# A change to a kernel

A Trainium2 kernel in Tile. Each change is traced through the code before it is run; then its result is given, and at the end why.

## The inputs

From the reference program:

~~~python
D_MODEL = 1024
BATCH = 1
SEQ = 1024
DEPTH = 1
HEAD_DIM = 64
BLOCK = 128
A_Q_HEADS = 16
A_KV_HEADS = 2
A_GROUP = A_Q_HEADS // A_KV_HEADS
A_WINDOW = 128
B_PATTERNS = ((128, 1), (512, 4), (2048, 16))
B_HEADS_PER_GROUP = 8
B_HEADS = B_HEADS_PER_GROUP * len(B_PATTERNS)
A_Q_W = A_Q_HEADS * HEAD_DIM
A_KV_W = A_KV_HEADS * HEAD_DIM
B_W = B_HEADS * HEAD_DIM
B_OUT_W = B_HEADS_PER_GROUP * HEAD_DIM
IN_W = A_Q_W + 2 * A_KV_W + 3 * B_W + 2 * D_MODEL
D_FF = -(-8 * D_MODEL // (3 * 256)) * 256
ROPE_THETA = 10000.0
LN_EPS = 1e-5
DEEPNORM_ALPHA = (2 * DEPTH) ** 0.25
DEEPNORM_BETA = (8 * DEPTH) ** -0.25
NEG_INF = -1e30
kernel_name = "hybrid_swa_sink_dilated_gated_deepnorm_adaln"
_drawn_inputs = setup_inputs
def setup_inputs(seed: int = 0) -> dict:
    key = jax.random.key(seed)
    ks = jax.random.split(key, 20)
    f32 = jnp.float32
    nrm = lambda k, shape, scale: jax.random.normal(k, shape, f32) * scale
    x = jax.random.normal(ks[0], (BATCH, SEQ, D_MODEL), f32)
    c = jax.random.normal(ks[1], (BATCH, D_MODEL), f32)
    offset = jax.random.randint(ks[2], (BATCH, 1), 0, 1024, dtype=jnp.int32)
    positions = offset + jnp.arange(SEQ, dtype=jnp.int32)[None, :]
    return {
        "x": x,
        "c": c,
        "positions": positions,
        "w_ada": nrm(ks[3], (DEPTH, D_MODEL, 6 * D_MODEL), 0.1 * D_MODEL ** -0.5),
        "b_ada": nrm(ks[4], (DEPTH, 6 * D_MODEL), 0.01),
        "w_in": nrm(ks[5], (DEPTH, D_MODEL, IN_W), D_MODEL ** -0.5),
        "sinks": nrm(ks[6], (DEPTH, A_Q_HEADS), 1.0),
        "w_branch_a": nrm(ks[7], (DEPTH, A_Q_W, D_MODEL), A_Q_W ** -0.5),
        "w_branch_b": nrm(ks[8], (DEPTH, B_OUT_W, D_MODEL), B_OUT_W ** -0.5),
        "w_o": nrm(ks[9], (DEPTH, D_MODEL, D_MODEL), DEEPNORM_BETA * D_MODEL ** -0.5),
        "ln1_g": 1.0 + nrm(ks[10], (DEPTH, D_MODEL), 0.02),
        "ln1_b": nrm(ks[11], (DEPTH, D_MODEL), 0.02),
        "w_gate_up": nrm(ks[12], (DEPTH, D_MODEL, 2 * D_FF), D_MODEL ** -0.5),
        "w_down": nrm(ks[13], (DEPTH, D_FF, D_MODEL), DEEPNORM_BETA * D_FF ** -0.5),
        "ln2_g": 1.0 + nrm(ks[14], (DEPTH, D_MODEL), 0.02),
        "ln2_b": nrm(ks[15], (DEPTH, D_MODEL), 0.02),
    }
def setup_inputs(seed=0):
    import zlib
    import numpy as np
    out = dict(_drawn_inputs(seed))
    spreads = {}
    factors = {'b_ada': 7.675,
     'sinks': 8.0,
     'ln1_g': 2.804,
     'ln1_b': 2.72,
     'ln2_g': 2.873,
     'ln2_b': 2.865}
    for name, (base, spread) in spreads.items():
        noise = np.random.default_rng([zlib.crc32(name.encode()), seed]).standard_normal(out[name].shape)
        drawn = base * np.exp(spread * noise) if base else spread * noise
        out[name] = __import__('jax').numpy.asarray(drawn.astype(out[name].dtype))
    for name, factor in factors.items():
        out[name] = (out[name] * factor).astype(out[name].dtype)
    return out
~~~

## The kernel

This version passes the check below. Parts that the changes do not touch are left out, as marked.

~~~python
import math
from contextlib import ExitStack
import numpy as np
import concourse.bass as bass
import concourse.tile as tile
from concourse import mybir
from concourse._compat import with_exitstack
F32 = mybir.dt.float32
F32R = mybir.dt.float32r
I32 = mybir.dt.int32
AF = mybir.ActivationFunctionType
OP = mybir.AluOpType
PSUM = bass.MemoryType.PSUM
DRAM = bass.MemoryType.DRAM
P = 128
T = 1024
D = 1024
KC = D // P
HD = 64
NB = T // P
TH = T // 2
A_PAIRS = 8
B_PAIRS = 4
B_DIL = (1, 4, 16)
D_FF = 2816
NF = D_FF // P
# ... lines 27 to 34 left out
class Weights:
# ... lines 36 to 39 left out
    def add(self, src, kh, scale=None, dest=None):
        self.jobs.append((src, kh, scale, dest))
    def send(self):
        while self.sent < min(len(self.jobs) if self.limit is None else self.limit, len(self.done) + self.ahead):
# ... lines 44 to 52 left out
    def step(self):
# ... lines 54 to 58 left out
        _, kh, _, dest = self.jobs[i]
        raw = self.raws.pop(i)
        if dest is None:
            hi, lo = [self.pool.tile([P, 512], F32R, name=s, tag=s, bufs=4) for s in ("w_hi", "w_lo")]
        else:
            hi, lo = dest()
        self.nc.scalar.activation(hi, raw, AF.Copy)
        self.nc.vector.tensor_tensor(lo, raw, hi, op=OP.subtract)
        self.done.append((hi, lo, kh))
        self.send()
    def prepare(self, pieces):
        while len(self.done) < min(self.used + pieces, len(self.jobs)):
# ... lines 71 to 80 left out
class Pairs:
    def __init__(self, nc, pool, wpool, source):
        self.nc, self.pool, self.wpool, self.source = nc, pool, wpool, source
        self.raws, self.sums, self.first, self.ready = {}, {}, {}, []
# ... lines 85 to 88 left out
    def first_load(self, p):
        self.first[p] = []
        for h in (H0, H1):
            raw = self.wpool.tile([P, TH], F32, name="w_raw", tag="w_raw", bufs=3)
            self.nc.sync.dma_start(raw, self.source(p, 0)[:, h])
            self.first[p].append(raw)
    def add(self, p, step, own=None):
# ... lines 96 to 100 left out
        elif step == 1:
            tt(self.sums[p][1], self.sums[p][0], r1[:, H0], op=OP.subtract)
        elif step == 2:
# ... lines 104 to 106 left out
    def weights(self, p, i):
        if self.first.get(p):
            return self.first[p].pop(0)
# ... lines 110 to 112 left out
    def split(self, p, i):
        hi, lo = [self.wpool.tile([P, 512], F32R, name=s, tag=s, bufs=4) for s in ("w_hi", "w_lo")]
        src = self.weights(p, i)
        self.nc.scalar.activation(hi, src, AF.Copy)
        self.nc.vector.tensor_tensor(lo, src, hi, op=OP.subtract)
        self.ready.append((hi, lo))
@with_exitstack
def decoder_layer(ctx: ExitStack, tc: tile.TileContext, I, out, dbg=None):
# ... lines 121 to 123 left out
    wpool = ctx.enter_context(tc.tile_pool(name="wpool", bufs=2))
    bigu = ctx.enter_context(tc.tile_pool(name="bigu", bufs=8))
# ... lines 126 to 134 left out
    def split(hi, lo, src):
        nc.scalar.activation(hi, src, AF.Copy)
        nc.vector.tensor_tensor(lo, src, hi, op=OP.subtract)
# ... lines 138 to 142 left out
    def wide(name, pool, parts=((0, 0), (0, 1), (1, 0), (1, 1))):
        ts = {(s, t, k): pool.tile([P, 4, TH], F32R, name=f"{name}{s}{t}{k}", tag="big")
              for t, k in parts for s in range(2)}
        return (lambda s, t, k: ts[s, t, k // 4][:, k % 4]), ts
    u, u_t = wide("u", bigu, ((1, 0), (0, 0), (0, 1), (1, 1)))
# ... lines 148 to 150 left out
    def mac(ps, w, m, first, last):
        nc.tensor.matmul(ps, w[0], m[0], start=first, stop=False)
        nc.tensor.matmul(ps, w[0], m[1], start=False, stop=False)
        nc.tensor.matmul(ps, w[1], m[0], start=False, stop=last)
    ws = Weights(nc, wpool)
    EARLY = 3
    early_gate_dc, lead_gate_dc = 3, 6
    def add_chunk(src, pieces, kh, scale=None, dest=None):
        for i in range(pieces):
            ws.add(src[:, i * 512:(i + 1) * 512], kh, scale, dest)
# ... lines 161 to 169 left out
    for x, _ in gate_pairs[:EARLY_PAIRS]:
# ... lines 171 to 174 left out
    late, pools = {}, {"bigu": bigu}
    def pair_dest(store, key, pool, name):
        def dest():
            if key not in store:
                store[key] = [pools[pool(key)].tile([P, 2, D], F32R, name=name, tag="big"), 0]
            hl, c = store[key]
            store[key][1] += 1
            return hl[:, 0, c * 512:(c + 1) * 512], hl[:, 1, c * 512:(c + 1) * 512]
        return dest
    for eh in range(2):
        for kp in range(4):
            add_chunk(I["w_o"][eh, kp], 2, 1, lambda eh=eh: gates[2][:, eh * 512:(eh + 1) * 512],
                      pair_dest(late, kp, lambda kp: "low", "o_hl") if eh else None)
# ... lines 188 to 208 left out
    h_d = dram.tile([NF, P, T], F32, name="h_d")
    hs_d = dram.tile([NF // 2, 4, P, TH], F32, name="hs_d")
    wt2_d = dram.tile([NF // 2, 4, P, TH], F32, name="wt2_d")
# ... lines 212 to 214 left out
    with tc.tile_pool(name="pro", bufs=2) as pro:
# ... lines 216 to 254 left out
        pc = [ps_t.tile([P, TH], F32, name="pt") for _ in range(2)]
# ... lines 256 to 292 left out
        def first_macs(j):
# ... lines 294 to 301 left out
            def low(e, k):
                mms(e, k, 0, 1)
            steps = [(high, x) for x in todo] + [(low, x) for x in todo]
# ... lines 305 to 309 left out
            hh, lh, hl = (0, 0), (1, 0), (0, 1)
            if j == 0:
                for e, t, x in ([(e, 0, hh) for e in range(3)] + [(0, 0, lh), (0, 0, hl), (3, 0, hh)]
                                + [(e, 0, x) for x in (lh, hl) for e in (1, 2)] + [(e, 1, hh) for e in range(NE)]
                                + [(e, 1, lh) for e in range(3)] + [(3, 0, lh), (3, 0, hl), (3, 1, lh)]
                                + [(e, 1, hl) for e in range(NE)]):
                    one(e, t, *x)
                return
            if j == 2:
                for es, x in ((range(NE), hh), (range(2), lh), (range(NE), hl), (range(2, NE), lh)):
# ... lines 320 to 324 left out
        def table_steps():
# ... lines 326 to 328 left out
            yield
            nc.scalar.activation(turn, ang, AF.Copy, scale=1.0 / (2.0 * math.pi), bias=ROUND)
            nc.scalar.activation(turn, turn, AF.Copy, bias=-ROUND)
            yield
            nc.vector.scalar_tensor_tensor(ang, turn, -TWO_PI[0], ang, op0=OP.mult, op1=OP.add)
            yield
            nc.vector.scalar_tensor_tensor(ang, turn, -TWO_PI[1], ang, op0=OP.mult, op1=OP.add)
            yield
            nc.vector.scalar_tensor_tensor(ang, turn, -TWO_PI[2], ang, op0=OP.mult, op1=OP.add)
            nc.vector.tensor_scalar(ang, ang, -PI_F, PI_F, op0=OP.max, op1=OP.min)
            yield
# ... lines 340 to 342 left out
            yield
        def early_high(j, part=None):
            if j not in early_w:
# ... lines 346 to 349 left out
                early[j] = [pool.tile([P, TH], F32, name=("pj", "s", "po", "pt")[j]) for _ in range(2)]
            c = slice(0, T) if part is None else HEAD[part]
            nc.scalar.activation(low_t["e", j][0][:, c], raw_t[j][:, c], AF.Copy)
        def early_low(j, part=None):
            c = slice(0, T) if part is None else HEAD[part]
            hi, lo = low_t["e", j]
            nc.vector.tensor_tensor(lo[:, c], raw_t[j][:, c], hi[:, c], op=OP.subtract)
# ... lines 357 to 408 left out
        for _ in tables:
# ... lines 410 to 414 left out
    def soon(n, fn):
        later.append([n, fn])
# ... lines 417 to 422 left out
    def flush():
        while later:
            tick()
    def gemm_u(ps, w, steps=(1, 5)):
        n = 0
        for t in range(2):
            for k in range(KC):
                mac(ps[t], w(k), (u(0, t, k), u(1, t, k)), k == 0, k == KC - 1)
                if k % 2:
# ... lines 432 to 434 left out
                    yield t if k == KC - 1 else None
    def project(e, evacuate):
        if e in early:
            ps = early.pop(e)
# ... lines 439 to 442 left out
        ps = [ps_pj.tile([P, TH], F32, name="pj") for _ in range(2)]
        for t in gemm_u(ps, w):
            if t is not None:
                evacuate(t, ps[t])
            yield
# ... lines 448 to 467 left out
    def q_stacks(e, r, box):
        def stack(res, h):
# ... lines 470 to 473 left out
            box.setdefault("q", []).append(q)
# ... lines 475 to 478 left out
    def k_stacks(e, r, box):
        def stack(res, h):
# ... lines 481 to 487 left out
            box.setdefault("kh", []).append(kh)
            box.setdefault("kl", []).append(kl)
# ... lines 490 to 507 left out
    def scores(un, qr):
# ... lines 509 to 512 left out
        pss = [ps_s.tile([P, 2, 2, P], F32, name="s") for _ in range(2)]
        blocks = [(i, 2 * qr + i, 0 if prev(2 * qr + i) else 1) for i in range(2)]
        for i, b, lo in blocks:
            for h in range(2):
                for n, ks in enumerate((khs, kls)):
                    nc.tensor.matmul(pss[h][:, i, lo:], box["q"][h][:, b * P:(b + 1) * P],
                                     ks[h][:, (b - 1 + lo) * P:(b + 1) * P], start=i == 0 and n == 0,
                                     stop=i == 1 and n == 1, skip_group_check=True)
        for h in range(2):
            for i, b, lo in blocks:
                nc.vector.tensor_tensor_reduce(
                    out=probs[:, h, i, lo:], in0=pss[h][:, i, lo:], in1=un["mask"][:, lo:], scale=-QS,
# ... lines 525 to 533 left out
    def slots_of(un, b0, b1):
        slots = []
        for b in range(b0, b1):
            if un["prev"](b):
                slots.append((b, b - 1))
            slots.append((b, b))
        return slots
    def turn_probs(un, qr):
        probs, half = un.pop(("probs", qr)), qr // 2
# ... lines 543 to 557 left out
    def weigh(un, half):
        slots = slots_of(un, 4 * half, 4 * half + 4)
        jobs, i = [], 0
        while i < len(slots):
            b, kb = slots[i]
            n = 2 if i + 1 < len(slots) and slots[i + 1][1] == kb else 1
            jobs.append((kb, i, n, (b - 4 * half) * P))
            i += n
        po = ps_o.tile([P, TH], F32, name="po")
        pts = un.pop(("pts", half))
# ... lines 568 to 596 left out
    def send_sums(p):
        es = sums.pop(("es", p))
# ... lines 599 to 603 left out
    def fetch_bcast(key, src):
        last = key in [(B_PAIRS - 1, g) for g in range(3)]
        wb = att.tile([P, T], F32, name="vt" if last else "wb", bufs=1)
        for h in range(2):
            nc.sync.dma_start(wb[h * 64:(h + 1) * 64], src[h:h + 1].to_broadcast([64, T]))
        sums[key] = wb
    def scale_a(p):
        o = outs.pop(p)
        nc.vector.tensor_tensor(o, o, sums.pop(p), op=OP.mult)
# ... lines 613 to 615 left out
    def combine_load(p):
# ... lines 617 to 619 left out
        for g, r in enumerate(B_DIL):
            for s in range(2):
                for h in range(2):
                    src = st_d[p, g, s, h].rearrange("(r b j) -> b r j", r=r, b=NB)
                    nc.sync.dma_start(st[h * 8:(h + 1) * 8, g, s].rearrange("p (r j) -> p r j", r=r), src)
# ... lines 625 to 633 left out
    def combine_weights(p):
        buf = sums.pop(p)
# ... lines 636 to 646 left out
    def combine_apply(p, g):
        og, o0, r = outs[p, g], outs[p, 0], B_DIL[g]
        nc.vector.tensor_tensor(og, og, sums.pop((p, g)), op=OP.mult)
# ... lines 650 to 659 left out
    for p in range(B_PAIRS):
        for g in range(3):
            units.append({"b": (p, g), "box": {}, "prev": see_prev[g], "mask": masks[g]})
    for p in range(A_PAIRS):
        units.append({"a": p, "kv": p // 4, "box": {}, "prev": see_prev[0], "mask": mask_a,
# ... lines 665 to 667 left out
        nc.scalar.activation(dst, ps, AF.Tanh, scale=0.5)
        nc.vector.tensor_scalar(dst, dst, 0.5, 0.5, op0=OP.mult, op1=OP.add)
    def act_sigmoid(dst, ps):
        nc.scalar.activation(dst, ps, AF.Tanh, scale=0.5)
        nc.scalar.activation(dst, dst, AF.Copy, bias=0.5, scale=0.5)
    def stream():
        for n, un in enumerate(units):
            if "b" in un:
                p, g = un["b"]
                base, r = (p * 3 + g) * 3, B_DIL[g]
                yield from k_stacks(base, r, un["box"])
                yield from values(base + 1, r, un["box"])
                yield from q_stacks(base + 2, r, un["box"])
            else:
                yield from q_stacks(36 + un["a"] + 2 * (un["a"] > 0), 1, un["box"])
                if un["a"] == 0:
                    yield from values(37, 1, kv_a)
                    yield from k_stacks(38, 1, kv_a)
            if n == 0:
                g = att.tile([P, T], F32, name="wb", bufs=1)
                yield from project(46 + lead_gate_dc, lambda t, ps: act_sigmoid(g[:, t * TH:(t + 1) * TH], ps))
                nc.sync.dma_start(ga_d[lead_gate_dc], g)
        for dc in tail_gates:
            last = dc == tail_gates[-1]
            g = att.tile([P, T], F32, name="vt" if last else "r", bufs=1)
            sigmoid = act_sigmoid if last else sigmoid_half
            yield from project(46 + dc, lambda t, ps: sigmoid(g[:, t * TH:(t + 1) * TH], ps))
            (nc.gpsimd if last else nc.sync).dma_start(ga_d[dc], g)
    lengths = [8 if n == 0 else 24 if "b" in un else 24 if un["a"] == 0 else 8 for n, un in enumerate(units)]
    ends = np.cumsum(lengths)
    total = ends[-1] + 8 * len(tail_gates)
    flow = stream()
    def pump(upto):
        while progress[0] < min(upto, total):
# ... lines 702 to 706 left out
    def tasks(n, i):
        last = unit(n - 1)
        if "b" in last and i == 0:
            send_stats(last)
            if last["b"][1] == 2:
                combine_load(last["b"][0])
        parts = (combine_shares, combine_weights, lambda p: fetch_bcast((p, 0), wt_d[p, 0]))
        if "b" in last and last["b"][1] == 2 and i > (last["b"][0] == B_PAIRS - 1):
            parts[i - 1 - (last["b"][0] == B_PAIRS - 1)](last["b"][0])
        if "a" in last and i == 2:
            send_sums(last["a"])
        if "a" in last and i == 3 and last["a"] < A_PAIRS - 1:
            fetch_bcast(last["a"], wa_d[last["a"]])
        last = unit(n - 2)
        if last.get("b", (0, 0))[1] == 2:
            p = last["b"][0]
# ... lines 723 to 726 left out
        if "a" in last and i == 1 and last["a"] < A_PAIRS - 1:
            scale_a(last["a"])
# ... lines 729 to 733 left out
    def input_sums(k, c, i):
# ... lines 735 to 747 left out
        elif i == 2:
# ... lines 749 to 756 left out
    gate_banks = early.pop(NE - 1)
    pump(1)
    g_early = att.tile([P, T], F32, name="cst", bufs=1)
    for t, ps in enumerate(gate_banks):
# ... lines 761 to 763 left out
    pump(ends[0] + LEAD + 2)
    for s in range(len(subs) + 2):
        n, i = divmod(s, 4)
        start = ends[min(n, len(units) - 1)] + LEAD if n < len(units) else total
        stop = ends[n + 1] + LEAD if n + 1 < len(units) else total
# ... lines 769 to 793 left out
    for _ in flow:
# ... lines 795 to 800 left out
    misc = ctx.enter_context(tc.tile_pool(name="misc", bufs=1, side="right", reuse_waits="tile"))
    gp_ctx = ExitStack()
    gp = gp_ctx.enter_context(tc.tile_pool(name="gp", bufs=1, side="right", reuse_waits="tile"))
    pools["low"] = low = ctx.enter_context(tc.tile_pool(name="low", bufs=6, reuse_waits="tile"))
    ph2b = ExitStack()
    mix = ph2b.enter_context(tc.tile_pool(name="mix", bufs=2, reuse_waits="tile"))
# ... lines 807 to 810 left out
    def send_parts(upto):
        while o_sent[0] < min(upto, len(o_src)) and len(o_raws) < 2:
            raw = mix.tile([P, T], F32, name="o_raw", bufs=2)
            nc.sync.dma_start(raw, o_src[o_sent[0]])
            o_raws.append(raw)
            o_sent[0] += 1
    last_wb = []
    def o_part(pool):
        raw = o_raws.pop(0)
        p = o_made[0]
        if p == A_PAIRS - 1:
            nc.vector.tensor_tensor(raw, raw, last_wb.pop(), op=OP.mult)
        hl = pool.tile([P, 2, T], F32R, name="o_hl", tag="big")
        split(hl[:, 0], hl[:, 1], raw)
        o_made[0] += 1
        send_parts(len(o_src))
        return hl
    def fetch_last():
# ... lines 829 to 831 left out
        last_wb.append(wb)
    shsc = misc.tile([P, 2, KC], F32, name="shsc")
    def ada_steps():
        for m in (2, 3, 4):
            acc = mix.tile([P, T], F32, name="acc", bufs=1)
            raws = {}
            for k in range(KC + 1):
                if k < KC:
                    raws[k] = mix.tile([P, T], F32, name="a_raw", bufs=2)
# ... lines 841 to 843 left out
                elif k > 1:
                    nc.vector.scalar_tensor_tensor(acc, raws[k - 1], c_act[:, k - 1:k], acc, op0=OP.mult, op1=OP.add)
                yield
            yield
            if m == 2:
                gt = mix.tile([P, T], F32, name="gate2", bufs=1)
                nc.sync.dma_start(gt, I["b_ada"][:, m * D:(m + 1) * D].to_broadcast([P, D]))
                hl = [mix.tile([P, T], F32R, name="a_hl", tag="a_raw", bufs=2) for _ in range(2)]
                split(*hl, acc)
                yield
                yield
                for t in range(2):
                    s = slice(t * TH, (t + 1) * TH)
                    ps = ps_2.tile([P, TH], F32, name="p2")
                    for x in range(2):
                        nc.tensor.matmul(ps, ones_r, hl[x][:, s], start=x == 0, stop=x == 1)
# ... lines 860 to 871 left out
    B = {}
    def operand(name, pool):
        B[name] = [pool.tile([P, 4, TH], F32R, name=f"{name}{s}", tag="big") for s in ("h", "l")]
    def split_to(name, k, src, eng=None):
        hi, lo = B[name]
        nc.scalar.activation(hi[:, k], src, AF.Copy)
        (eng or nc.vector).tensor_tensor(lo[:, k], src, hi[:, k], op=OP.subtract)
    def product(pieces, ps, i, first, between=None):
        hi, lo = pieces.ready.pop(0)
        b = B[PRODUCTS[i]]
        for k in range(4):
# ... lines 883 to 885 left out
            for n, (w, m) in enumerate(((hi, b[0]), (hi, b[1]), (lo, b[0]))):
                nc.tensor.matmul(ps, w[:, c], m[:, k], start=first and k == 0 and n == 0, stop=k == 3 and n == 2,
                                 skip_group_check=True)
    gw = Pairs(nc, gp, wpool, lambda p, s: I["w_in"][46 + gate_pairs[p][s]])
    for name, t, k in (("b11", 0, 0), ("b21", 0, 1), ("b22", 1, 1)):
        B[name] = [u_t[s, t, k] for s in range(2)]
    for name in ("t2", "t1", "t3"):
        operand(name, low)
    operand("t4", bigu)
# ... lines 895 to 897 left out
    def load_sums(pool, tag, n):
        for _ in range(n):
            name, k = t_todo.pop(0)
            raw = pool.tile([P, 2, TH], F32, name="xs", tag=tag, bufs=2)
            nc.sync.dma_start(raw, t_d[T_AT[name], k:k + 2].rearrange("k p c -> p k c"))
            t_raw.append((name, slice(k, k + 2), raw))
    def next_sums(n):
        for _ in range(n):
            if t_raw:
                split_to(*t_raw.pop(0))
    def piece():
        ws.step()
        gw.ready.append(ws.done[ws.used][:2])
        ws.used += 1
    load_sums(mix, "o_raw", 2)
    load_sums(mix, "a_raw", 2)
    acc, gated = {}, {}
    done, stored = [], []
    def after():
# ... lines 917 to 919 left out
        for tile, x, t, tanh in done:
# ... lines 921 to 923 left out
            stored.append(lambda tile=tile, x=x, t=t: nc.sync.dma_start(ga_d[x][:, t * TH:(t + 1) * TH], tile))
        done.clear()
    def early_gate(p):
        gated[p] = mix.tile([P, TH], F32, name="gy", tag="half", bufs=4)
        nc.scalar.activation(gated[p], acc[p][0], AF.Copy)
        nc.vector.tensor_tensor(gated[p], gated[p], acc[p].pop(1), op=OP.add)
        done.append((gated[p], gate_pairs[p][0], 0, True))
    jobs = [(p, i) for p in range(len(gate_pairs)) for i in range(2 if p < EARLY_PAIRS else 0, 7)]
    prepared = [0]
    def prepare(upto):
        while prepared[0] < min(upto, len(jobs)):
# ... lines 935 to 937 left out
            gw.split(p, i)
            prepared[0] += 1
    for _ in range(ws.used, len(ws.done)):
        gw.ready.append(ws.done[ws.used][:2])
        ws.used += 1
    for n in range(2 * EARLY_PAIRS):
        p, i = divmod(n, 2)
        acc.setdefault(p, []).append(ps_2.tile([P, TH], F32, name="p2"))
        product(gw, acc[p][i], i, True)
        while len(gw.ready) < min(3, 2 * EARLY_PAIRS - 1 - n):
# ... lines 948 to 963 left out
    def gate_pair(p, i, x, ps, g):
        first, second = gate_pairs[p]
# ... lines 966 to 968 left out
        elif i == 1:
            nc.vector.tensor_tensor(g["c11"], g["c11"], x, op=OP.add)
            done.append((g["c11"], first, 0, True))
        elif i == 2:
            g["gt"] = mix.tile([P, T], F32, name="gt", bufs=2)
            nc.scalar.activation(g["gt"][:, H0], x, AF.Copy)
        elif i == 3:
            g["sx"] = gp.tile([P, T], F32, name="sx", bufs=1)
            nc.scalar.activation(g["sx"][:, H0], x, AF.Copy)
        elif i == 4:
            nc.scalar.activation(g["sx"][:, H1], x, AF.Copy)
            nc.gpsimd.tensor_tensor(g["sx"][:, H1], g["sx"][:, H1], g["sx"][:, H0], op=OP.add)
        elif i == 5:
            nc.vector.tensor_tensor(g["gt"][:, H0], g["gt"][:, H0], x, op=OP.add)
            done.append((g["sx"][:, H1], second, 1, True))
            done.append((g["gt"][:, H0], first, 1, True))
        else:
            nc.scalar.activation(g["gt"][:, H1], x, AF.Tanh, scale=0.5)
            done.append((g["gt"][:, H1], second, 0, False))
    parts = []
    n = 0
    for p in range(len(gate_pairs)):
        ps = dict(zip("ab", acc[p])) if p in acc else {}
        g, last = {}, p == len(gate_pairs) - 1
        for i in range(7):
# ... lines 994 to 1005 left out
            if i in (2, 3, 4) and not last:
# ... lines 1007 to 1009 left out
            if last:
# ... lines 1011 to 1014 left out
                if 2 <= i < 6:
                    parts.append(o_part(bigu))
                if i >= 4:
                    ws.step()
            elif p and i in (1, 2, 4, 6) or (p == 1 and i == 3):
# ... lines 1020 to 1024 left out
    merged = [zp.tile([P, 4, T], F32, name="zt", tag="zt") for _ in range(2)]
# ... lines 1026 to 1031 left out
    def merge(b, dc, t, ps, g):
# ... lines 1033 to 1035 left out
        elif b == 1:
# ... lines 1037 to 1042 left out
    def split_merged(dcs):
        for dc in dcs:
            for t in range(2):
                split(mg(0, t, dc), mg(1, t, dc), mrg(dc, t))
# ... lines 1047 to 1049 left out
    for i, (b, dc) in enumerate(steps):
# ... lines 1051 to 1053 left out
        ps = [ps_2.tile([P, TH], F32, name="p2") for _ in range(2)]
        for n, (t, k) in enumerate([(t, k) for t in range(2) for k in range(4)] if dc not in (0, KC - 1) else
                                   [(t, k) for k in range(4) for t in range(2)]):
            s = slice(t * TH, (t + 1) * TH)
            mac(ps[t], w(k), (parts[k][:, 0, s], parts[k][:, 1, s]), k == 0, k == 3)
            if n == 3:
                ws.step()
        if i >= len(steps) - 5:
            for j in range(len(ws.done), ws.sent - 1):
                ws.scale(j)
        if i == len(steps) - 1:
            ws.step()
        if (b == 0 and 2 <= dc < 6) or (b == 1 and dc in (3, 5)):
            following.append(o_part(low))
        if b == 1 and dc == KC - 1:
            following += [o_part(low) for _ in range(2)]
        if dc == KC - 1:
            parts, following = following, []
        for t in range(2):
            merge(b, dc, t, ps[t], gts.get(i))
        next(ada, None)
        fetch_gate(i + 1)
        if i == 2 * KC + 1:
            mg, _ = wide("m", bigu)
        if i >= 2 * KC + 3:
            split_merged((i - 2 * KC - 3,))
    split_merged(range(5, 8))
    for _ in ada:
        pass
    B.clear()
    def norm_params(n):
        gb = misc.tile([P, 2, D], F32, name="gb", tag="gb")
        for i, s in enumerate("gb"):
            nc.sync.dma_start(gb[:, i], I[f"ln{n}_{s}"].to_broadcast([P, D]))
        return gb
    bst = {}
    def half_stats(tb, eh):
        if tb not in bst:
            bst[tb] = misc.tile([P, 2, 6], F32, name="bst", bufs=3)
        nc.vector.bn_stats(bst[tb][:, eh], zrow(tb)[:, eh * 512:(eh + 1) * 512])
    def moments(tb):
        mv = misc.tile([P, 2], F32, name="bmv", bufs=3)
        nc.vector.bn_aggr(mv, bst.pop(tb))
        rs = misc.tile([P, 2], F32, name="brs", bufs=3)
        nc.vector.tensor_scalar(rs[:, 0:1], mv[:, 1:2], EPS, None, op0=OP.add)
        nc.scalar.activation(rs[:, 0:1], rs[:, 0:1], AF.Sqrt)
        return mv, rs
    def norm_quick(tb, gb, dst=None):
        z = zrow(tb)
        mv, rs = moments(tb)
        nc.vector.scalar_tensor_tensor(z, z, mv[:, 0:1], gb[:, 0], op0=OP.subtract, op1=OP.mult)
        nc.vector.reciprocal(rs[:, 0:1], rs[:, 0:1])
        for c in ((slice(0, D),) if dst is None else (slice(0, 512), slice(512, D))):
            nc.vector.scalar_tensor_tensor(z[:, c], z[:, c], rs[:, 0:1], gb[:, 1, c], op0=OP.mult, op1=OP.add)
            if dst is not None:
                nc.sync.dma_start(dst[tb * P:(tb + 1) * P, c], z[:, c])
    def norm_shared(tb, gb, dst):
        z = zrow(tb)
        mv, rs = moments(tb)
        nc.vector.reciprocal(rs[:, 0:1], rs[:, 0:1])
        nc.vector.scalar_tensor_tensor(rs[:, 1:2], mv[:, 0:1], -1.0, rs[:, 0:1], op0=OP.mult, op1=OP.mult)
# ... lines 1115 to 1121 stand in the diff
    def zrow(tb):
        return zt[tb // 4][:, tb % 4, :]
    def m_blk(k, tb):
        c = slice((tb % 4) * P, (tb % 4 + 1) * P)
        return mg(0, tb // 4, k)[:, c], mg(1, tb // 4, k)[:, c]
    xr_t, XB = {}, (4, 6)
    def fetch_x(tb, eh, pool):
        xr_t[tb, eh] = pool.tile([P, 512], F32, name="xr", tag="half" if eh == 0 else "r", bufs=XB[eh])
        nc.sync.dma_start(xr_t[tb, eh], I["x"][tb * P:(tb + 1) * P, eh * 512:(eh + 1) * 512])
    def fetch_pair(tb, tag):
        pair = mix.tile([P, T], F32, name="xr2", tag=tag, bufs=2)
        for i in range(2):
            xr_t[tb + i, 0] = pair[:, i * 512:(i + 1) * 512]
            nc.sync.dma_start(xr_t[tb + i, 0], I["x"][(tb + i) * P:(tb + i + 1) * P, :512])
    def residual(ps, tb, eh):
        nc.vector.scalar_tensor_tensor(zrow(tb)[:, eh * 512:(eh + 1) * 512], xr_t.pop((tb, eh)), ALPHA, ps,
                                       op0=OP.mult, op1=OP.add)
    banks = [ps_2.tile([P, TH], F32, name="p2") for _ in range(NB)]
    for tb in range(XB[0]):
        fetch_x(tb, 0, mix)
    for kp in range(4):
        if kp in (1, 2):
            fetch_pair(2 * kp + 2, ("o_raw", "gt")[kp - 1])
        w = ws.take(2)
        for k2 in range(2):
            k = 2 * kp + k2
            for tb in range(NB):
                mac(banks[tb], m_blk(k, tb), w(k2), k == 0, k == KC - 1)
                if tb == 1 or (tb == 5 and k >= 2):
                    ws.step()
    for tb in range(NB):
        residual(banks[tb], tb, 0)
    w_late = [ws.take(2) for _ in range(4)]
    ps2x.close()
    ph2b.close()
    gx = ctx.enter_context(tc.tile_pool(name="gx", bufs=2, side="right", reuse_waits="tile"))
    x2_ctx = ExitStack()
    x2p = x2_ctx.enter_context(tc.tile_pool(name="x2p", bufs=1, side="right", reuse_waits="tile"))
    ps_f = ctx.enter_context(tc.tile_pool(name="ps_f", bufs=6, space=PSUM, reuse_waits="tile"))
    ps_x = ctx.enter_context(tc.tile_pool(name="ps_x", bufs=2, space=PSUM, reuse_waits="tile"))
    lnpp = misc.tile([P, 2, KC], F32, name="lnpp")
    nc.sync.dma_start(lnpp.rearrange("p a b -> p (a b)"), I["ln1_pp"])
    nc.vector.tensor_tensor(lnpp, lnpp, shsc[:, 1:2].to_broadcast([P, 2, KC]), op=OP.mult)
    nc.vector.tensor_tensor(lnpp[:, 1], lnpp[:, 1], shsc[:, 0], op=OP.add)
    def normalize(tb):
        z = zrow(tb)
        mv, rs = moments(tb)
        nc.vector.reciprocal(rs[:, 0:1], rs[:, 0:1])
        nc.vector.scalar_tensor_tensor(rs[:, 1:2], mv[:, 0:1], -1.0, rs[:, 0:1], op0=OP.mult, op1=OP.mult)
        nc.scalar.activation(z, z, AF.Identity, bias=rs[:, 1:2], scale=rs[:, 0:1])
    def gain(tb, gb1):
        nc.gpsimd.tensor_tensor(zrow(tb), zrow(tb), gb1[:, 0], op=OP.mult)
        nc.gpsimd.tensor_tensor(zrow(tb), zrow(tb), gb1[:, 1], op=OP.add)
    def turned(dst, t, dc):
        px = ps_x.tile([P, 4, P], F32, name="px")
        for i in range(4):
            nc.tensor.transpose(px[:, i, :], zt[t][:, i, dc * P:(dc + 1) * P], ident)
        nc.scalar.activation(dst, px.rearrange("p a b -> p (a b)"), AF.Identity,
                             bias=lnpp[:, 1, dc:dc + 1], scale=lnpp[:, 0, dc:dc + 1])
    raw11 = low.tile([P, 4, TH], F32, name="raw11", tag="big")
    raw21 = x2p.tile([P, 4, TH], F32, name="raw21")
    def early_input(dc):
        name, raw, k = ("b11", raw11, dc) if dc < 4 else ("b21", raw21, dc - 4)
        if name not in B:
            operand(name, bigu)
        turned(raw[:, k], 0, dc)
        split_to(name, k, raw[:, k], nc.gpsimd)
    gu = Pairs(nc, gx, wpool, lambda p, s: I["w_gate_up"][s * NF + p])
    INPUT_AT = {4: (7,), 5: (3, 5, 7), 6: (3, 5, 7), 7: (3,)}
    spare = misc.tile([P, 4, TH], F32, name="spare", tag="gb")
# ... lines 1192 to 1194 left out
    for tb in range(NB):
        half_stats(tb, 0)
        ps = ps_f.tile([P, TH], F32, name="pf")
# ... lines 1198 to 1210 left out
        if tb in (3, 4):
            gu.split(tb - 3, 0)
            gu.split(tb - 3, 1)
# ... lines 1214 to 1217 left out
    for name, pool in (("t2", bigu), ("t1", bigu), ("t3", low), ("b22", low)):
        operand(name, pool)
    raw_t2 = low.tile([P, 4, TH], F32, name="raw_t2", tag="big")
# ... lines 1221 to 1229 left out
    def late_rest(name, ks=range(4)):
        if name not in B:
            operand(name, low)
        for k in ks:
            r12, r22 = late[k]
            split_to(name, k, {"t2": raw_t2[:, k], "t1": raw11[:, k], "t3": r12, "b22": r22, "t4": raw21[:, k]}[name])
    def early_gate(p):
        gated[p] = spare[:, 0] if p == 1 else wpool.tile([P, TH], F32, name="w_raw", tag="w_raw", bufs=3)
        nc.scalar.activation(gated[p], acc[p][0], AF.Copy)
        nc.vector.tensor_tensor(gated[p], gated[p], acc[p].pop(1), op=OP.add)
    opening = [(p, i) for p in range(EARLY_PAIRS) for i in range(2)] + [(0, 2), (0, 3), (0, 4)]
    for n, (p, i) in enumerate(opening[:-3]):
        acc.setdefault(p, []).append(ps_f.tile([P, TH], F32, name="pf"))
        product(gu, acc[p][i], i, True, (lambda: late_input(n - 1)) if 1 <= n <= 4 else None)
        if 1 <= n <= 4:
            late_rest("t1", (n - 1,))
            late_rest("t2", (n - 1,))
        if n:
            gu.split(*opening[n + 3])
        if n in (2, 4, 6):
            early_gate(n // 2 - 1)
        if n == 2:
            gu.first_load(3)
        if n == 5:
            late_rest("t3")
        if n == 6:
            late_rest("b22")
        if n == 7:
            for k in range(4):
                nc.vector.tensor_tensor(raw21[:, k], raw21[:, k], raw_t2[:, k], op=OP.subtract)
    jobs = [(p, i) for p in range(NF) for i in range(2 if p < EARLY_PAIRS else 0, 7)]
    prepared = [3]
    def g_prepare(upto):
        while prepared[0] < min(upto, len(jobs)):
            p, i = jobs[prepared[0]]
            if i == 5 and p > 1:
                gu.add(p, 3)
            gu.split(p, i)
            prepared[0] += 1
    def last_ada():
        acc5 = misc.tile([P, T], F32, name="gate5", bufs=1)
        for k in range(KC):
            raw = ev.tile([P, T], F32, name="a_raw", bufs=1)
            nc.scalar.dma_start(raw, I["w_ada"][k * P:(k + 1) * P, 5 * D:])
            yield
            yield
            yield
            if k == 0:
                nc.vector.tensor_scalar(acc5, raw, c_act[:, 0:1], None, op0=OP.mult)
            else:
                nc.vector.scalar_tensor_tensor(acc5, raw, c_act[:, k:k + 1], acc5, op0=OP.mult, op1=OP.add)
            yield
        hl = [ev.tile([P, T], F32R, name=n, tag=n, bufs=1) for n in ("a_raw", "a_lo")]
        split(*hl, acc5)
        yield
        nc.sync.dma_start(acc5, I["b_ada"][:, 5 * D:].to_broadcast([P, D]))
        yield
        for t in range(2):
            s = slice(t * TH, (t + 1) * TH)
            ps = ps_x.tile([P, TH], F32, name="px")
            for x in range(2):
                nc.tensor.matmul(ps, ones_r, hl[x][:, s], start=x == 0, stop=x == 1)
            nc.vector.tensor_tensor(acc5[:, s], ps, acc5[:, s], op=OP.add)
        nc.vector.tensor_scalar(acc5, acc5, 1.0, None, op0=OP.add)
        gates[5] = acc5
    ada = last_ada()
    NP = NF // 2
# ... lines 1297 to 1330 stand in the diff
            tiles.append(gx.tile([P, TH], F32, name="s3", bufs=1))
            return tiles[:2], tiles[2:]
        if lane == 1:
            tiles = [ev.tile([P, T], F32, name=n, tag=n, bufs=1) for n in ("a_raw", "a_lo")]
        else:
            gb = misc.tile([P, 2, D], F32, name="gb", tag="gb")
# ... lines 1337 to 1347 stand in the diff
    DN = 7 * NP
    def dn_load(upto):
        while len(dn_raw) < min(upto, DN):
            u = len(dn_raw)
            i, j = ORDER[u // NP], u % NP
            raw = gx.tile([P, 2, TH], F32, name="dn", tag="r1" if u % 2 else "r2", bufs=2)
            dn_raw[u] = raw
            f = 2 * j + (i in (1, 5, 6))
            rows = slice(f * P, (f + 1) * P)
            nc.sync.dma_start(raw[:, 0], {0: h_d[f][:, H0], 1: h_d[f][:, H0], 2: hs_d[j, 0], 3: hs_d[j, 3], 4: hs_d[j, 1],
# ... lines 1358 to 1369 stand in the diff
        ps = dict(zip("ab", acc.pop(p))) if p in acc else {}
        if p == 1:
            x2_ctx.close()
            ev = ctx.enter_context(tc.tile_pool(name="ev", bufs=1, side="right", reuse_waits="tile"))
        s, g = {}, [None, None]
        def kept(name):
            if p:
                return ev.tile([P, TH], F32, name=name, bufs=4 if name == "g" else 1)
            return x2p.tile([P, TH], F32, name="r", tag="r", bufs=6)
        for i in range(7):
            if (p, i) in jobs:
                g_prepare(n + 3)
            if (p, i) == (0, 5):
                early_gate(3)
            bank = "abacaca"[i]
            if bank not in ps and (p, i) in jobs:
                ps[bank] = ps_f.tile([P, TH], F32, name="pf")
            if (p, i) in jobs:
                product(gu, ps[bank], i, i in (0, 1, 3))
                n += 1
            x = ps.get(bank)
            if i in (0, 2):
                g[i // 2] = gated.get(p) if i == 0 else None
                if not g[i // 2]:
                    g[i // 2] = kept("g")
                    nc.scalar.activation(g[i // 2], x, AF.Copy)
            if (p, i) == (0, 2):
                g_prepare(4)
                late_rest("t4")
            if i in (3, 4):
                s[i] = kept(f"c{i}")
                nc.scalar.activation(s[i], x, AF.Copy)
            if i in (1, 5):
                t = i // 5
                if t or p not in gated:
                    nc.vector.tensor_tensor(g[t], g[t], x, op=OP.add)
                if t or p:
                    nc.scalar.activation(g[t], g[t], AF.Silu)
            if i == 4:
                nc.gpsimd.tensor_tensor(s[4], s[4], s[3], op=OP.add)
            if i == 6:
                nc.vector.tensor_tensor(g[0], g[0], x, op=OP.mult)
                nc.vector.tensor_tensor(g[1], g[1], s[4], op=OP.mult)
                for t in range(2):
                    nc.sync.dma_start(h_d[p][:, t * TH:(t + 1) * TH], g[t])
# ... lines 1415 to 1421 stand in the diff
            else:
                if i == 0:
                    dn_load(2)
                if i >= 3:
                    dn_prepare(2 * i - 4, 4)
            sums_ahead(p, i)
            if p == 3 and i == 0:
                gb1 = norm_params(1)
            if p > 1:
                next(ada, None)
            if i == 6 and 3 <= p < 3 + NB:
                gain(p - 3, gb1)
    gb2 = norm_params(2)
    def dn_add(tb, eh, ps, first):
        es = slice(eh * 512, (eh + 1) * 512)
        z = zrow(tb)[:, es]
        tmp = ev.tile([P, TH], F32, name="g", bufs=4)
        nc.vector.tensor_tensor(tmp, ps, gates[5][:, es], op=OP.mult)
        nc.vector.scalar_tensor_tensor(z, z, ALPHA if first else 1.0, tmp, op0=OP.mult, op1=OP.add)
# ... lines 1441 to 1447 stand in the diff
        bst[tb] = st8[:, tb * 12:(tb + 1) * 12].rearrange("p (a b) -> p a b", a=2)
    bank_a = [ps_f.tile([P, TH], F32, name="pf") for _ in range(4)]
    bank, ends = None, []
    for n, i in enumerate(ORDER[:-1]):
# ... lines 1452 to 1482 stand in the diff
            ends.append(norm_shared(4 + t, gb2, out))
def _chunks(w, kc):
    n = w.shape[1] // P
    return np.ascontiguousarray(w.reshape(kc, P, n, P).transpose(2, 1, 0, 3).reshape(n, P, kc * P))
def _layout(a):
    x = a["x"][0]
    w_in = a["w_in"][0]
    half = np.arange(HD // 2)
    perm = np.concatenate([half[:16], half[:16] + 32, half[16:], half[16:] + 32])
    def rot(w):
        return w.reshape(D, -1, HD)[:, :, perm].reshape(D, -1)
    qa, ka, va, qb, kb, vb, ga, gb = np.split(w_in, np.cumsum([1024, 128, 128, 1536, 1536, 1536, 1024]), axis=1)
    cols = []
    for p in range(B_PAIRS):
        for g in range(3):
            c = slice(g * 512 + p * P, g * 512 + (p + 1) * P)
            cols += [rot(kb[:, c]), vb[:, c], rot(qb[:, c])]
    cols += [rot(qa[:, :P]), va, rot(ka), rot(qa[:, P:]), ga, gb]
    wa = a["w_ada"][0]
    wb = a["w_branch_a"][0]
    i = np.arange(P)[:, None]
    j = np.arange(P)[None, :]
    cur, strict, incl = i >= j, j > i, j >= i
    bias = lambda m: np.where(m, 0.0, NEG).astype(np.float32)
    lane = np.arange(P) % HD
    fi = 16 * (lane // 32) + lane % 16
    freq = np.stack([(10000.0 ** (-fi / 32.0)), np.where(lane % 32 < 16, -1.0, 1.0),
                     np.full(P, np.pi / 2)], 1).astype(np.float32)
    f = np.ascontiguousarray
    return {
        "x": x,
        "xT": f(x.T.reshape(KC, P, T)),
        "c": f(a["c"][0].reshape(KC, P).T),
        "positions": a["positions"],
        "w_ada_m": f(wa[:, :2 * D].reshape(D, 2, KC, P).transpose(2, 3, 1, 0).reshape(KC, P, 2 * D)),
        "w_ada": wa,
        "b_ada": a["b_ada"],
        "b_ada_pp": f(a["b_ada"][0].reshape(48, P).T),
        "w_in": _chunks(np.concatenate(cols, axis=1), KC),
        "sinks": a["sinks"],
        "w_branch_a": f(np.stack([_chunks(wb[:512], 4), _chunks(wb[512:], 4)])),
        "w_branch_b": _chunks(a["w_branch_b"][0], 4),
        "w_o": f(a["w_o"][0].reshape(4, 2, P, 2, 512).transpose(3, 0, 2, 1, 4).reshape(2, 4, P, 1024)),
        "ln1_g": a["ln1_g"], "ln1_b": a["ln1_b"],
        "ln1_pp": f(np.concatenate([a["ln1_g"][0].reshape(KC, P).T, a["ln1_b"][0].reshape(KC, P).T], axis=1)),
        "w_gate_up": _chunks(a["w_gate_up"][0], KC),
        "w_down": a["w_down"][0],
        "ln2_g": a["ln2_g"], "ln2_b": a["ln2_b"],
        "k_ident": np.eye(P, dtype=np.float32),
        "k_mask": f(np.stack([bias(strict), bias(incl), bias(cur)], 1)),
        "k_mask_c": bias(cur & (i // 64 == j // 64)),
        "k_freq": f(freq),
    }
def kernel(**inputs):
    import concourse.bacc as bacc
    from concourse.bass_utils import run_bass_kernel_spmd
    arrays = _layout({k: np.asarray(v) for k, v in inputs.items()})
    nc = bacc.Bacc("TRN2", target_bir_lowering=False, num_devices=1, dynamic_dma_scratch_size=2048)
    feed, aps = {}, {}
    for name, a in arrays.items():
        a = np.ascontiguousarray(a)
        feed[f"in_{name}"] = a
        aps[name] = nc.dram_tensor(f"in_{name}", a.shape, mybir.dt.from_np(a.dtype), kind="ExternalInput").ap()
    out = nc.dram_tensor("out", (T, D), F32, kind="ExternalOutput").ap()
# ... lines 1547 to 1550 left out
~~~

## The check

Each version is built for the chip and then run in the instruction-level simulator with its race detector on. The run must end, and the outputs must be finite and agree with the reference within bounds. A version can fail by a data race, a semaphore race, a deadlock, NaN or inf, wrong values, a read of memory that it has not written, or a refusal by the build. The simulator fills memory that was never written with NaN and refuses most reads of bytes that still belong to an earlier tile. Tile gives a tile its slot at its first write; tiles of one tag take their slots in the order in which the code first writes them, while other ready work may be reordered; a deadlock over slots is found when the kernel is built.

## Change 1, to the kernel above

~~~diff
--- before.py
+++ after.py
@@ -1115,7 +1115,7 @@
         nc.scalar.activation(z, z, AF.Identity, bias=rs[:, 1:2], scale=rs[:, 0:1])
         def finish():
             nc.vector.tensor_tensor(z, z, gb[:, 0], op=OP.mult)
-            nc.gpsimd.tensor_tensor(z, z, gb[:, 1], op=OP.add)
+            nc.vector.tensor_tensor(z, z, gb[:, 1], op=OP.add)
             nc.sync.dma_start(dst[tb * P:(tb + 1) * P], z)
         return finish
     zt = [zp.tile([P, 4, T], F32, name="zt", tag="zt") for _ in range(2)]
@@ -1297,34 +1297,44 @@
     ORDER = (0, 1, 2, 3, 5, 4, 6)
     sets = [(kind, j) for kind in "wh" for j in range(NP)]
     def sum_set(kind, j, x, y):
+        queue = nc.gpsimd if (kind, j) == ("h", NP - 1) else nc.scalar
         for i, halves in enumerate((x, y)):
             f = 2 * j + i
             src = I["w_down"][f * P:(f + 1) * P, :] if kind == "w" else h_d[f]
             for t in range(2):
-                nc.scalar.dma_start(halves[t], src[:, t * TH:(t + 1) * TH])
+                queue.dma_start(halves[t], src[:, t * TH:(t + 1) * TH])
         for _ in range(5):
             yield
         (x0, x1), (y0, y1) = x, y
         tt = nc.vector.tensor_tensor
+        while not granted():
+            yield
         if kind == "w":
             tt(x0, x1, x0, op=OP.subtract)
             tt(x1, y1, x1, op=OP.subtract)
             yield
+            while not granted():
+                yield
             tt(y1, y1, x0, op=OP.subtract)
             tt(y0, y0, y1, op=OP.subtract)
         else:
             tt(y1, x1, y1, op=OP.add)
             tt(x1, x0, x1, op=OP.subtract)
             yield
+            while not granted():
+                yield
             tt(x0, y1, x0, op=OP.subtract)
             tt(y0, y0, x0, op=OP.subtract)
         yield
         yield
         for i, tile in enumerate((x0, x1, y0, y1)):
             nc.sync.dma_start((wt2_d if kind == "w" else hs_d)[j, i], tile)
-        for _ in range(4):
-            yield
-    lanes = [None] * 3
+        for _ in range(5):
+            yield
+    lanes, slot = [None] * 3, [False]
+    def granted():
+        free, slot[0] = slot[0], False
+        return free
     def lane_tiles(lane):
         if lane == 0:
             tiles = [wpool.tile([P, TH], F32, name="w_raw", tag="w_raw", bufs=3) for _ in range(3)]
@@ -1337,11 +1347,12 @@
             tiles = [gb[:, 0], gb[:, 1]]
         return [[x[:, H0], x[:, H1]] for x in tiles]
     def sums_ahead(p, i):
+        slot[0] = p == NF or i in (0, 1, 5, 6)
         for lane, first in enumerate((4, 8, 11)):
             if lanes[lane] and next(lanes[lane], "end") == "end":
                 lanes[lane] = None
             if (not lanes[lane] and (p, i) > (first, 0) and p < (20, NF + 1, 20)[lane] and sets
-                    and (sets[0][0] == "w" or 2 * sets[0][1] + 1 < p)):
+                    and (sets[0][0] == "w" or 2 * sets[0][1] + 1 < p - (p < NF and i < 3))):
                 lanes[lane] = sum_set(*sets.pop(0), *lane_tiles(lane))
                 next(lanes[lane])
     dn_raw, dn_op = {}, {}
@@ -1358,12 +1369,29 @@
                                           5: hs_d[j, 2], 6: h_d[f][:, H1]}[i])
             nc.sync.dma_start(raw[:, 1], {0: I["w_down"][rows, H0], 1: I["w_down"][rows, H0], 2: wt2_d[j, 3], 3: wt2_d[j, 0],
                                           4: wt2_d[j, 1], 5: I["w_down"][rows, H1], 6: wt2_d[j, 2]}[i])
+    places = ["bigu"] * 8 + ["low"] * 6 + ["w"] * 2
+    def dn_place(u):
+        if u == 33:
+            places.insert(0, "a")
+        place = places.pop(0)
+        places.append(place)
+        if place == "w":
+            hi, lo = [[wpool.tile([P, 512], F32R, name=s, tag=s, bufs=4) for _ in range(2)] for s in ("w_hi", "w_lo")]
+            for i in range(2):
+                split(hi[i], lo[i], dn_raw[u][:, i])
+            return hi, lo
+        if place == "a":
+            hl = [ev.tile([P, 2, TH], F32R, name=n, tag=n, bufs=1) for n in ("a_raw", "a_lo")]
+        else:
+            op = pools[place].tile([P, 2, 2, TH], F32R, name="dn", tag="big")
+            hl = [op[:, x] for x in range(2)]
+        split(*hl, dn_raw[u])
+        return [[x[:, i] for i in range(2)] for x in hl]
     def dn_prepare(upto, ahead):
         while len(dn_op) < min(upto, DN):
             u = len(dn_op)
             dn_load(u + 1)
-            dn_op[u] = pools["bigu" if u % 14 < 8 else "low"].tile([P, 2, 2, TH], F32R, name="dn", tag="big")
-            split(dn_op[u][:, 0], dn_op[u][:, 1], dn_raw[u])
+            dn_op[u] = dn_place(u)
             dn_load(u + 1 + ahead)
     n = 0
     for p in range(NF):
@@ -1415,7 +1443,7 @@
             if (p, i) == (0, 4):
                 nc.scalar.activation(g[0], g[0], AF.Silu)
             if p + 1 < NF:
-                if i == 4 and p + 2 < NF:
+                if i == 5 and p + 2 < NF:
                     gu.load(p + 2)
                 if i in (2, 3, 4) and p:
                     gu.add(p + 1, i - 2)
@@ -1441,7 +1469,7 @@
     def dn_mac(ps, u, t, first, last):
         op, c = dn_op[u], slice(t * P, (t + 1) * P)
         for n, (x, y) in enumerate(((0, 0), (0, 1), (1, 0))):
-            nc.tensor.matmul(ps, op[:, x, 0, c], op[:, y, 1], start=first and n == 0, stop=last and n == 2,
+            nc.tensor.matmul(ps, op[x][0][:, c], op[y][1], start=first and n == 0, stop=last and n == 2,
                              skip_group_check=True)
     st8 = gx.tile([P, TH], F32, name="s3", bufs=1)
     for tb in range(NB):
@@ -1452,31 +1480,35 @@
         if i in (1, 3):
             bank = [(ps_f, ps_x)[t // 2].tile([P, TH], F32, name=("pf", "px")[t // 2]) for t in range(4)]
         ps = bank if i % 2 else bank_a
-        for j in range(NP):
+        tb0, eh, first = {0: (0, 0, True), 1: (0, 0, False), 2: (0, 1, True), 3: (4, 1, True), 4: (4, 1, False),
+                          5: (0, 1, False)}[i]
+        shared = NP - 3 if i == 4 else NP
+        for j in range(shared):
             u = n * NP + j
-            dn_prepare(u + 12, 4)
+            dn_prepare(u + (12 if u < 3 else 14 if u < 22 else 15), 4)
             for t in range(4):
                 dn_mac(ps[t], u, t, i in (0, 1, 3) and j == 0, j == NP - 1)
             sums_ahead(NF, 1)
-            if i == 4:
-                if 1 <= j < 9 and j % 2:
-                    ends.append(norm_shared(j // 2, gb2, out))
-                elif 1 <= j < 9:
-                    ends.pop(0)()
-        tb0, eh, first = {0: (0, 0, True), 1: (0, 0, False), 2: (0, 1, True), 3: (4, 1, True), 4: (4, 1, False),
-                          5: (0, 1, False)}[i]
+            if i == 4 and j in (3, 5):
+                ends.append(norm_shared(j // 2 - 1, gb2, out))
+            elif ends:
+                ends.pop(0)()
+        dn_prepare(n * NP + NP + 14, 4)
         for t in range(4):
+            for j in range(shared, NP):
+                dn_mac(ps[t], n * NP + j, t, False, j == NP - 1)
             dn_add(tb0 + t, eh, ps[t], first)
             if not first:
                 half_stats(tb0 + t, eh)
-    dn_prepare(DN, 4)
     for t in range(4):
         for j in range(NP):
             dn_mac(bank_a[t], 6 * NP + j, t, False, j == NP - 1)
+            if t < 2 and j == 5:
+                ends.append(norm_shared(2 + t, gb2, out))
+        while ends:
+            ends.pop(0)()
         dn_add(4 + t, 0, bank_a[t], True)
         half_stats(4 + t, 0)
-        while ends:
-            ends.pop(0)()
         if t == 3:
             norm_quick(7, gb2, out)
         else:
~~~

### Trace

1. Diff, hunk by hunk.
 - `norm_shared.finish`: the second `z` add moves from gpsimd to vector.
 - `sum_set`: the last h set loads on the gpsimd queue, vector steps wait for `granted()`, and the tail is 5 yields instead of 4.
 - `sums_ahead`: sets `slot[0]`, and h sets start later while `i < 3`.
 - `dn_place`: spreads units over `bigu` (8), `low` (6), `w_hi`/`w_lo` (2 units) and, from u == 33, `a_raw`/`a_lo`.
 - `gu.load(p + 2)`: moves from i == 4 to i == 5.
 - `dn_mac`: indexes lists.
 - Final loop: look-ahead is 12, 14 or 15, the last 3 `j` of i == 4 go per bank, and the norms are re-timed.

2. Vector add in `finish`. `z` and `gb[:, 1]` are both SBUF on 128 partitions, starting at partition 0. The Trainium skill's VectorE page warns of two SBUF inputs starting in different quadrants; here both start in quadrant 0. It follows a vector multiply on the same `z`, which Tile orders by a tracked dependency. Legal.

3. Does `granted` exist before use? `sum_set` is a generator that first runs inside `sums_ahead`, after `lanes, slot = ...` and `def granted()` have executed. The name resolves. Each `sums_ahead` call sets `slot[0]` anew and one lane consumes it.

4. The real question: are the `hs_d` stores still coded before the `dn_load` that reads them, now that load look-ahead grew and sets run slower? Take a call index c = 7p + i, with slots at i in (0, 1, 5, 6). A set started at c tries its first vector step at c+5 and its second at least one call later (A2). It stores at A2+2 and ends, possibly restarting the lane, at A2+7.

5. Trips by hand.
 - Lane 0: w0 starts at 29 ((4,1)), steps at 34 and 35, ends 42. w1 steps 47, 48, ends 55. w2 steps 61, 62, ends 69.
 - Lane 1: w3 starts 57; slot 62 is taken by lane 0, so it steps 63, 64 and ends 71.
 - Then w4 (lane 0) ends 83 and w5 (lane 1) ends 85.
 - Lane 2: w6 starts 78, steps 83, 84, ends 91.
 - Then w7 ends 97, w8 99, w9 104, w10 111, all before any reader.
 - h0 (lane 1, start 99) ends 113; h1 (lane 2) 118; h2 (lane 0) 125; h3 127; h4 132; h5 139; h6 141; h7 146.
 - h8 (lane 0, start 139, p = 19, 17 < 19) steps 145, 146, stores 148, ends 153.

6. The last two sets. At 141, (20,1), h9 needs 19 < 20 - 1, which is false; it starts at 143, (20,3). First step at 148, i = 1. At 149 to 151 there is no slot, so the second is at 152. Stores come at 154, the first call of the final phase (u = 0), and the end is 159, u = 5. Only lane 1 may start at p = NF, since `(20, NF + 1, 20)` stops the others. h10 starts at u = 5, steps at u = 10 and 11 because `p == NF` always grants, and stores at u = 13.

7. The reader of `hs_d[10, 0]` is unit 32 (`ORDER[2]`, j = 10). At step u, `dn_prepare(u + 14, 4)` prepares through u+13 and loads through u+17. Unit 32 is therefore loaded at u = 15, before that step's `sums_ahead`. The extra `dn_prepare(25)` after u = 10 loads only to 28. The stores at u = 13 precede it by two calls. Unit 31 reads `hs_d[9]` at u = 14, stored at u = 0. The margin is thin but positive. Later units read `hs_d` and `wt2_d` later still.

8. h source order. h10 loads `h_d[20]` and `h_d[21]` at u = 5; `h_d[21]` is stored at (21,6). For others, `2j+1 < p` keeps the write earlier. A gpsimd DRAM-to-SBUF plain copy without a cast is an allowed SWDGE transfer.

9. Placement slots. Units 0 to 7 are bigu, 8 to 13 low, 14 and 15 w, 16 to 23 bigu, 24 to 29 low, 30 and 31 w, 32 bigu, 33 a. Then the period is 17: 34 to 40 bigu, 41 to 46 low, 47 and 48 w, 49 bigu, 50 a, and so on to 66 bigu, 67 a, 68 to 74 bigu, 75 and 76 low. Each w unit takes two `w_hi` and two `w_lo`; two such units fill the four slots exactly.

10. Can a unit wait for a matmul coded after it? Before u = 22 the furthest prepared is u+13, and it reuses the slot of a unit at least 16 back, at most u-3. From 22 on the furthest is u+14 with reuse distance 17, again u-3. Unit 34 takes bigu after unit 17 and is prepared at u = 21. Unit 14 is first written at u = 3, after every `gu` product is coded, so `gu`'s own `w_hi` tiles have their readers earlier.

11. Held-back macs of i == 4: units 63 to 65 are read after everything to 76 has been prepared, already at u = 62. Their places are low, w, w. Units 75 and 76 take the low slots of 58 and 59; 74 takes bigu after 57; 67 takes `a` after 50. None needs 63 to 65, so there is no cycle.

12. `a_raw`/`a_lo` at unit 33: prepared at u = 20. Lane 1's last access to them is the store at u = 13, and no set remains. `last_ada` needs about 40 calls from p = 2 and ends before lane 1 begins at (8,1). The tile is [P, 2, TH] F32R, 4096 bytes, the same as [P, T]. No growth.

13. Shapes. For w, `hi[i]` is [P, 512] against `dn_raw[u][:, i]`; the others return `x[:, i]` lists. `op[x][0][:, c]` is [128, 128] and `op[y][1]` [128, 512], same values as before. Start flags and `stop` at j == NP - 1 are kept; per-bank order for i == 4 is still j = 0 to 10.

14. `gu.load` at i == 5: raws p+2 are first used by `gu.add(p + 2, 0)` at (p+1, 2). With three splits ahead, (p+2, 0) is split at (p+1, 5) from p = 2 on. At (0,5) load(2) precedes (1,2). The bodies of `load` and `add` are left out, but the order of calls holds.

15. Norms. n == 5 is i = 4; tb 0 to 3 got their second statistics at n == 4. Rows 0 and 1 start at j = 3 and 5 and finish at j = 4 and 6. Row 2 starts at t = 0, j = 5 and finishes in that t; row 4 is appended then. t = 1 adds row 3 and finishes 4 and 3; t = 2 finishes 5; t = 3 finishes 6 and runs `norm_quick(7)`. All eight rows are written once. `finish` reads no `rs`, so the three-slot small tiles suffice. `st8` and `gb2` take `s3` and `gb` after lanes 0 and 2 stored (148 and 141).

16. Weighing. No fault was found. The riskiest access is the load of `hs_d[10, 0]` for unit 32 at u = 15, closed by `slot[0] = p == NF or ...`, which lets h10 store at u = 13. Residual doubt lies in unseen `Pairs.load` and tight slot order. The forecast is a pass.

Verdict before the run: it passes the check (chance of passing: 87 in 100).

### Result

The version passed the check. It also gave the right result on a Trainium2 chip.

## Why change 1 passed

A near version produced NaN or inf:

~~~text
NonfiniteError: hs_d_118 has 65536 nan elements, 100%
~~~

From that version to this one:

~~~diff
--- before.py
+++ after.py
@@ -1298,9 +1298,10 @@
     sets = [(kind, j) for kind in "wh" for j in range(NP)]
     def sum_set(kind, j, x, y):
+        queue = nc.gpsimd if (kind, j) == ("h", NP - 1) else nc.scalar
         for i, halves in enumerate((x, y)):
             f = 2 * j + i
             src = I["w_down"][f * P:(f + 1) * P, :] if kind == "w" else h_d[f]
             for t in range(2):
-                nc.scalar.dma_start(halves[t], src[:, t * TH:(t + 1) * TH])
+                queue.dma_start(halves[t], src[:, t * TH:(t + 1) * TH])
         for _ in range(5):
             yield
@@ -1347,10 +1348,10 @@
         return [[x[:, H0], x[:, H1]] for x in tiles]
     def sums_ahead(p, i):
-        slot[0] = i in (0, 1, 5, 6)
+        slot[0] = p == NF or i in (0, 1, 5, 6)
         for lane, first in enumerate((4, 8, 11)):
             if lanes[lane] and next(lanes[lane], "end") == "end":
                 lanes[lane] = None
             if (not lanes[lane] and (p, i) > (first, 0) and p < (20, NF + 1, 20)[lane] and sets
-                    and (sets[0][0] == "w" or 2 * sets[0][1] + 1 < p - (i < 3))):
+                    and (sets[0][0] == "w" or 2 * sets[0][1] + 1 < p - (p < NF and i < 3))):
                 lanes[lane] = sum_set(*sets.pop(0), *lane_tiles(lane))
                 next(lanes[lane])
~~~

The place that could most easily break is the last h set, j = 10, whose `hs_d` tiles the final phase loads. Every final-phase call is `sums_ahead(NF, 1)`, with NF = 22 and i = 1. The start test is `2 * sets[0][1] + 1 < p - (p < NF and i < 3)`: 21 < 22 - 0, true. So h10 starts at u = 5, when lane 1 finishes h9, and stores at u = 13. Unit 32, reading `hs_d[10, 0]`, is loaded at u = 15.

In the near version the same test is `p - (i < 3)`: 21 < 22 - 1, false on every final call. In the main loop p is at most 21, so it is false there too. h10 never starts and its four stores are never issued. The message, `hs_d_118 has 65536 nan elements, 100%`, fits: 65536 = 128 x 512, one whole `hs_d` tile. It does not name the index; likely `hs_d[10, 0]`. The rule comes from the code (a set that never starts is never stored) and from the check (unwritten memory is NaN).

The other differing lines decide nothing: i = 1 already satisfies `i in (0, 1, 5, 6)`, and the `queue` lines change only h10's loads, which the near version never issues. How the near version behaves on a chip was not run.

The trace in hindsight. Steps 6 and 7 decided it: h10 starts at u = 5 and stores at u = 13, two calls before its load; both recount correctly.

Step 16, "closed by `slot[0] = p == NF or ...`": false, and step 6's "because `p == NF` always grants" gives the same needless reason. The final calls pass i = 1, which already sets the slot; `p - (p < NF and i < 3)` is what lets h10 start.

Step 10, "Before u = 22 the furthest prepared is u+13" and "at most u-3": the call after each j loop prepares unit 24 at u = 10 and 35 at u = 21, u+14, reusing unit 8 at u = 10, u-2. Still safe.

Step 12, "about 40 calls": 34 yields, so 35.

Step 14 rested on the left-out bodies of `load` and `add`; the pass settles that doubt and the slot order in the simulator.

To carry over. When a change tightens the start test of background work, evaluate it with the exact arguments of the drain-phase calls, for the last item too, and confirm that item starts and is stored before its reader.
